# A change to a kernel

A Trainium2 kernel in Tile for eight cores. Each change is traced through the code before it is run; then its result is given, and at the end why.

## The inputs

From the reference program:

~~~python
D_MODEL = 1024
BATCH = 1
SEQ = 256
DEPTH = 2
ROPE_THETA = 500000.0
NORM_EPS = 1e-6
LN_EPS = 1e-5
Q_BLOCK = 128
N_EVEN = (DEPTH + 1) // 2
N_ODD = DEPTH // 2
A_WIDTH = D_MODEL // 2
A_QK_DIM = 64
A_HEADS = A_WIDTH // (2 * A_QK_DIM)
A_V_DIM = 2 * A_QK_DIM
A_ROT = A_QK_DIM // 4
B_WIDTH = D_MODEL // 2
B_GROUPS = 4
B_GROUP_CH = B_WIDTH // B_GROUPS
B_CHUNK = 128
EVEN_IN = 3 * A_WIDTH + 2 * B_WIDTH
C_WIDTH = D_MODEL // 2
C_WINDOWS = (2, 4, 8, 16)
C_GROUPS = len(C_WINDOWS)
C_GROUP_CH = C_WIDTH // C_GROUPS
D_HEADS = 8
D_NOPE = 64
D_ROPE = 32
D_V = 64
D_Q_RANK = 384
D_KV_RANK = 256
D_WIDTH = D_HEADS * D_V
ODD_IN = C_WIDTH + D_Q_RANK + D_KV_RANK + D_ROPE
FFN_DENSE = 2816
N_EXPERTS = 8
TOP_K = 2
FFN_EXPERT = 3584
kernel_name = "hybrid_diffattn_sgu_pool_mla_moe"
~~~

The reference program's inputs, by name, type and shape, before any split over the cores:

~~~text
x: bfloat16 [1, 256, 1024]
norm_mix_even: bfloat16 [1, 1024]
w_in_even: bfloat16 [1, 1024, 2560]
lam_q1: bfloat16 [1, 64]
lam_k1: bfloat16 [1, 64]
lam_q2: bfloat16 [1, 64]
lam_k2: bfloat16 [1, 64]
subln_g: bfloat16 [1, 128]
sgu_ln_g: bfloat16 [1, 512]
sgu_ln_b: bfloat16 [1, 512]
sgu_w: bfloat16 [1, 4, 128, 128]
sgu_b: bfloat16 [1, 4, 128]
w_out_even: bfloat16 [1, 1024, 1024]
norm_ffn_even: bfloat16 [1, 1024]
ffn_wg: bfloat16 [1, 1024, 2816]
ffn_wu: bfloat16 [1, 1024, 2816]
ffn_wd: bfloat16 [1, 2816, 1024]
norm_mix_odd: bfloat16 [1, 1024]
w_in_odd: bfloat16 [1, 1024, 1184]
pool_w: bfloat16 [1, 4, 128, 128]
pool_scale: bfloat16 [1, 512]
q_norm_g: bfloat16 [1, 384]
w_uq: bfloat16 [1, 384, 768]
kv_norm_g: bfloat16 [1, 256]
w_ukv: bfloat16 [1, 256, 1024]
w_out_odd: bfloat16 [1, 1024, 1024]
norm_ffn_odd: bfloat16 [1, 1024]
router: bfloat16 [1, 1024, 8]
moe_wg: bfloat16 [1, 8, 1024, 3584]
moe_wu: bfloat16 [1, 8, 1024, 3584]
moe_wd: bfloat16 [1, 8, 3584, 1024]
final_norm: bfloat16 [1024]
~~~

## The kernel

This version passes the check below. Parts that the changes do not touch are left out, as marked.

~~~python
import math
import ml_dtypes
import numpy as np
import concourse.bass as bass
import concourse.tile as tile
from concourse import mybir
BF = mybir.dt.bfloat16
FH = mybir.dt.float16
F32 = mybir.dt.float32
I32 = mybir.dt.int32
U32 = mybir.dt.uint32
OP = mybir.AluOpType
AF = mybir.ActivationFunctionType
AX = mybir.AxisListType
GROUPS = [list(range(8))]
ALL8 = ("core_a", "core_b", "hbm")
QUAD = ("core_a", "core_b")
NEG = -1.0e9
def input_shard_spec():
    return {
        "norm_ffn_even": (None, ALL8),
        "norm_mix_odd": (None, ALL8),
# ... lines 23 to 40 left out
def _rope(rot):
    pos = np.arange(256, dtype=np.float32)
    inv = (np.float32(500000.0) ** (-np.arange(0, rot, 2, dtype=np.float32) / np.float32(rot))).astype(np.float32)
    ang = (pos[:, None] * inv[None, :]).astype(np.float32)
    return np.cos(ang).astype(np.float32), np.sin(ang).astype(np.float32)
def _constants():
    i = np.arange(128)
    cf = {}
    cosd, sind = _rope(32)
    cosd, sind = cosd.reshape(2, 128, 16), sind.reshape(2, 128, 16)
    cf["rope"] = np.concatenate([np.concatenate([cosd[c], cosd[c], -sind[c], sind[c]], 1) for c in range(2)], 1)
    cosa, sina = _rope(16)
    pb, pf = [], []
    for r in range(8):
        g, c = r // 2, r % 2
        w = (2, 4, 8, 16)[g]
        t = np.arange(256)[:, None]
        s = (c * 128 + i)[None, :]
        cnt = np.minimum(s + 1, w)
        band = np.where((t <= s) & (t > s - w), 1.0 / cnt, 0.0) - (t == s)
        band = band.reshape(2, 128, 128).transpose(1, 0, 2).reshape(128, 256)
        kind = np.zeros((128, 2), np.float32)
        if 1 <= r < 5:
            kind[0:96, 0] = 1.0
        elif r >= 5:
            kind[0:96 if r < 7 else 64, 1] = 1.0
        pb.append(np.concatenate([band.astype(np.float16).view(ml_dtypes.bfloat16),
                                  kind.astype(ml_dtypes.bfloat16)], axis=1))
        own4 = np.where(i // 16 == r, 4.0 * (i % 16), -4096.0).astype(np.float32)
        own, oth = slice(c * 128, c * 128 + 128), slice(128 - c * 128, 256 - c * 128)
        pf.append(np.concatenate([x for q in (own, oth) for x in (cosa[q], cosa[q], -sina[q], sina[q])] + [np.full((128, 4), r, np.float32), np.repeat(own4[:, None], 2, axis=1), np.full((128, 2), 0.0 if c else NEG, np.float32),
                                                                                            np.repeat((4.0 * (i % 16)).astype(np.float32)[:, None], 2, axis=1), np.repeat((i % 4 - 1.5).astype(np.float32)[:, None], 2, axis=1)], axis=1))
    return cf, np.concatenate(pb, 0), np.concatenate(pf, 0)
class Ordered:
    def __init__(self, tc, eng):
        self._tc, self._eng = tc, eng
    def __getattr__(self, name):
        f = getattr(self._eng, name)
        def call(*a, **k):
            r = f(*a, **k)
            if hasattr(r, "ins"):
                self._tc.keep_in_program_order(r)
            return r
        return call
class Exchange:
    def __init__(self, tc, outs):
        self._cm = tc.collective(replica_groups=GROUPS, shared_outs=outs, sems=len(outs))
        self._cc = self._cm.__enter__()
        self._next = 0
    def send(self, out, in_, **pattern):
        sem = self._cc.sems[self._next]
        self._next += 1
        return sem, self._cc.remote_dma_broadcast_einops(out, in_, remote_sem=sem, **pattern), out
    def wait(self, sent):
        sem, inc, out = sent
        self._cc.wait_inc(sem, inc, acquire=[out])
    def swap(self, out, in_, **pattern):
        self.wait(self.send(out, in_, **pattern))
    def close(self):
        self._cm.__exit__(None, None, None)
def kernel(tc, ins, outs):
    nc = tc.nc
    cf, pb, pf = _constants()
    def pack(parts, dt):
        offs, o = {}, 0
        for k, v in parts.items():
            offs[k] = (o, o + v.shape[1])
            o += v.shape[1]
        return offs, np.ascontiguousarray(np.concatenate([v.astype(dt) for v in parts.values()], axis=1))
# ... lines 110 to 114 left out
    c_ = pid % 2
    g_ = pid // 2
    V, S, T = Ordered(tc, nc.vector), Ordered(tc, nc.scalar), Ordered(tc, nc.tensor)
    G = Ordered(tc, nc.gpsimd)
    Y = Ordered(tc, nc.sync)
    def load(out, in_, eng=None):
        return (eng or nc.sync).dma_start(out=out, in_=in_)
    def stream(out, in_, after=None):
        d = nc.sync.dma_start(out=out, in_=in_)
        if after is not None:
            tc.add_manual_dep(
                d.ins, after.ins.name,
                mybir.DependencyInfo(mybir.DependencyClass.Sync, mybir.DependencyReason.DATA),
                reason="keep the exchange ahead of the loads",
            )
        return d
    with tc.tile_pool(name="const", bufs=1) as kp, tc.tile_pool(name="ring", bufs=7) as wp:
        def kt(shape, dt, name):
            return kp.tile(shape, dt, name=name)
        diff = kt([128, 128], F32, "diff")
        G.iota(diff[:], pattern=[[1, 128]], base=0, channel_multiplier=-1, allow_small_or_imprecise_dtypes=True)
        iota1 = kt([128, 256], FH, "iota1")
        G.iota(iota1[:], pattern=[[1, 256]], base=1, channel_multiplier=0, allow_small_or_imprecise_dtypes=True)
# ... lines 138 to 144 left out
        V.memset(ones[:], 1.0)
        fold = kt([128, 2, 4, 2, 128], FH, "fold")
        CF = kt([128, cf_np.shape[1]], F32, "CF")
        PF = kt([128, pf.shape[1]], F32, "PF")
        ident = kt([128, 128], BF, "ident")
        identh = kt([128, 128], FH, "identh")
        lt_ = kt([128, 128], BF, "lt")
        le_ = kt([128, 128], BF, "le")
        tri = kt([128, 128], BF, "tri")
        V.tensor_scalar(out=ident[:], in0=diff[:], scalar1=0.0, scalar2=None, op0=OP.is_equal)
        V.tensor_scalar(out=identh[:], in0=diff[:], scalar1=0.0, scalar2=None, op0=OP.is_equal)
        V.tensor_scalar(out=lt_[:], in0=diff[:], scalar1=0.0, scalar2=None, op0=OP.is_gt)
        V.tensor_scalar(out=le_[:], in0=diff[:], scalar1=0.0, scalar2=None, op0=OP.is_ge)
        V.tensor_scalar(out=tri[:], in0=diff[:], scalar1=0.0, scalar2=NEG, op0=OP.is_gt, op1=OP.mult)
        consts = {"ident": ident, "identh": identh, "lt": lt_, "le": le_, "tri": tri, "iota1": iota1}
        kb = lambda n: consts[n][:]
        kf = lambda n: CF[:, cf_off[n][0]:cf_off[n][1]]
        h1T = [kt([128, 128], F32, f"h1T{c}") for c in range(2)]
        h2T = [kt([128, 128], F32, f"h2T{c}") for c in range(2)]
        with_nc = nc.allow_non_contiguous_dma(reason="small vectors")
        with_nc.__enter__()
        vecf = kt([128, 25], F32, "vecf")
        rw = kt([128, 8], BF, "rw")
        rwf = kt([128, 8], F32, "rwf")
        fg = kt([128, 256], BF, "fg")
        eps = kt([128, 1], F32, "eps")
        V.memset(eps[:], 1e-6)
        def fill(dst, n):
            for _ in range(n):
                T.matmul(dst, lhsT=fw[:, 0:128], rhs=fw[:, 0:dst.shape[-1]], start=True, stop=True, skip_group_check=True)
        def rpow(out, in_, n):
            G.tensor_tensor(out=out, in0=in_, in1=mhalf[:, 0:n], op=OP.pow)
        NCH = 7
        wgc, wuc, wdq = [None] * NCH, [None] * NCH, [None] * 4
        def slot(pool, name):
            return pool.tile([128, 8192], BF, name=name, tag="slot")
        pieces = []
        def kbytes(ap):
            return 2 * int(np.prod(ap.shape)) / 1000.0 * (1.83 if ap.shape[-1] < 256 else 1.0)
        def gu_alloc(ch):
            t = slot(wp, f"gu{ch}")
            wgc[ch] = t[:, 0:4096].rearrange("p (k f) -> p k f", k=8)
            wuc[ch] = t[:, 4096:8192].rearrange("p (k f) -> p k f", k=8)
            fs = slice(ch * 512, ch * 512 + 512)
            for dst, src in ((wgc[ch], ins["moe_wg"]), (wuc[ch], ins["moe_wu"])):
                v = src[0, 0, :, fs].rearrange("(k p) f -> p k f", p=128)
                for h in range(4):
                    pieces.append((dst[:, 2 * h:2 * h + 2, :], v[:, 2 * h:2 * h + 2, :]))
        def dn_alloc(pool, b):
            t = slot(pool, f"dn{b}")
            wdq[b] = t[:, 0:7168].rearrange("p (k d) -> p k d", k=28)
            v = ins["moe_wd"][0, 0, :, b * 256:b * 256 + 256].rearrange("(k p) d -> p k d", p=128)
            cuts = (0, 7, 14, 21, 24, 27, 28) if b == 3 else (0, 7, 14, 21, 28)
            for lo, hi in zip(cuts, cuts[1:]):
                pieces.append((wdq[b][:, lo:hi, :], v[:, lo:hi, :]))
        def window(kb_, after):
            while pieces and (kb_ is None or kb_ >= 0.5 * kbytes(pieces[0][0])):
                if kb_ is not None:
                    kb_ -= kbytes(pieces[0][0])
                stream(*pieces.pop(0), after=after)
        with tc.tile_pool(name="early", bufs=1) as ep, \
                tc.tile_pool(name="ps", bufs=7, space=bass.MemoryType.PSUM) as pp, \
                tc.tile_pool(name="psf", bufs=1, space=bass.MemoryType.PSUM) as fp:
            def et(shape, dt, name, tag=None, bufs=None):
                kw = {"tag": tag, "bufs": bufs} if tag else {}
                return ep.tile(shape, dt, name=name, **kw)
            def bank(dt=F32):
                return pp.tile([128, 512 if dt == F32 else 1024], dt, name="ps")
# ... lines 213 to 215 left out
            GP = G
# ... lines 217 to 221 left out
            load(x_own[:], ins["x"][0, bass.ds(c_ * 128, 128), :], Y)
            load(x_oth[:], ins["x"][0, bass.ds(128 - c_ * 128, 128), :], Y)
            win = et([128, 8, 640], BF, "win", tag="w10", bufs=1)
            we = ins["w_in_even"][0]
            def win_load(j):
                src = we[:, bass.ds(g_ * 128 + 512 * j, 128)]
                load(win[:, :, j * 128:j * 128 + 128], src.rearrange("(k p) f -> p k f", p=128), Y)
            def lam_load(j):
                load(rows[20 + j:21 + j, 0:64], ins[("lam_q1", "lam_k1", "lam_q2", "lam_k2")[j]][0:1, :], Y)
            win_load(4)
            load(PF[:], d_pf[bass.ds(pid * 128, 128), :], Y)
            win_load(0)
            lam_load(0)
# ... lines 235 to 244 left out
            load(rows[3:4, :], ins["sgu_b"][0, 0:1, :], GP)
            load(rows[4:12, :], ins["norm_ffn_odd"][0, :].rearrange("(k p) -> k p", p=128), GP)
            load(rows[12:16, 0:96], ins["q_norm_g"][0, :].rearrange("(k p) -> k p", p=96), GP)
            load(rows[16:18, 0:96], ins["kv_norm_g"][0, 0:192].rearrange("(k p) -> k p", p=96), GP)
            load(rows[18:19, 0:64], ins["kv_norm_g"][0:1, 192:256], GP)
            load(rows[19:20, :], ins["norm_ffn_odd"][0:1, bass.ds(pid * 128, 128)], GP)
            PB = et([128, 258], BF, "PB")
            bc = et([128, 2, 128], BF, "bc")
            sw = et([128, 128], BF, "sw")
            wo = et([128, 4, 256], BF, "wo")
            ffw = slot(wp, "ffw")
            wgu = [ffw[:, i * 2816:i * 2816 + 2816].rearrange("p (k f) -> p k f", k=8) for i in range(2)]
            load(sw[:], ins["sgu_w"][0, 0, :, :], Y)
# ... lines 258 to 269 left out
            wkv = et([96, 3, 128], BF, "wkv")
            wuqg = et([96, 4, 96], FH, "wuqg")
            wkvg = et([96, 3, 128], FH, "wkvg")
            pw = et([128, 128], BF, "pw")
            wod = et([128, 1024], BF, "wod")
            vps = et([64, 2, 25], F32, "vps")
            wo_ = ins["w_out_odd"][0]
            load(wl[:], wio[:, bass.ds((pid * 7 // 8) * 96 + 512, 96)].rearrange("(k p) f -> p k f", p=128))
            late = [
                (PB[:], d_pb[bass.ds(pid * 128, 128), :]),
                (CF[:], d_cf[:, :]),
                (wuq[:], ins["w_uq"][0].rearrange("(k p) f -> p k f", p=96)),
                (wx[:], wio[:, bass.ds(g_ * 128, 128)].rearrange("(k p) f -> p k f", p=128)),
                (wkv[:, 0:2], ins["w_ukv"][0, 0:192].rearrange("(k p) f -> p k f", p=96)),
                (wkv[0:64, 2], ins["w_ukv"][0, 192:256, :]),
                (pw[:], ins["pool_w"][0, 0, :, :]),
                (rw[:], ins["router"][0]),
                (wod[0:64].rearrange("p (g n) -> p g n", g=4), wo_[0:512, :].rearrange("(g f e) n -> f g (e n)", g=4, e=2)),
                (wod[64:128].rearrange("p (h n) -> p h n", h=8), wo_[512:1024, :].rearrange("(h f) n -> f h n", h=8)),
                (fg[:], ins["final_norm"].rearrange("(b f) -> b f", b=4).unsqueeze(0).to_broadcast([32, 4, 256])),
            ]
            for each in late[:3]:
                stream(*each)
            pieces.extend(late[3:])
            for ch in range(6):
                gu_alloc(ch)
            ident, identh = kb("ident"), kb("identh")
            ones1 = ones[:, 0:1]
            fb = fp.tile([128, 512], F32, name="fb")
            gmf = et([128, 8], F32, "gmf")
            gff = vecf[:, 4:12]
            mask_a = et([128, 128], BF, "mask_a")
            band = PB[:, 0:256].bitcast(FH).rearrange("p (j s) -> p j s", j=2)
            st = et([128, 4], F32, "st")
            rst = et([128, 4], F32, "rst")
            junk = et([128, 1024], BF, "junk")
            xT = [et([128, 8, 128], FH, f"xT{h}") for h in range(2)]
            lnr = et([128, 8, 2], F32, "lnr")
            catR = et([128, 8, 2, 128], FH, "catR", tag="big", bufs=2)
# ... lines 309 to 311 left out
            def xpose(h, xx):
                ps = bank(BF)
                for k in range(8):
                    T.transpose(ps[:, k * 128:k * 128 + 128], xx[:, k * 128:k * 128 + 128], ident)
                for k in (0, 4):
                    V.tensor_tensor(out=xT[h][:, k:k + 4], in0=ps[:, k * 128:k * 128 + 512].rearrange("p (k t) -> p k t", k=4),
                                    in1=gmf[:, k:k + 4].unsqueeze(2).to_broadcast([128, 4, 128]), op=OP.mult)
            def rstd(h, xx):
                S.activation(out=junk[:], in_=xx[:], func=AF.Square, accum_out=st[:, h:h + 1])
                V.tensor_scalar(out=st[:, 2 + h:3 + h], in0=st[:, h:h + 1], scalar1=1.0 / 1024, scalar2=1e-6, op0=OP.mult, op1=OP.add)
                rpow(rst[:, h:h + 1], st[:, 2 + h:3 + h], 1)
            def proj(dst, h, j):
                for k in range(8):
                    T.matmul(dst, lhsT=xT[h][:, k], rhs=win[:, k, j * 128:j * 128 + 128], start=k == 0, stop=k == 7)
            fill(fb[:], 3)
            pgm = bank(BF)
            T.transpose(pgm[:, 0:8], gm[:], ident[0:8, 0:8])
            V.tensor_copy(gmf[:], pgm[:, 0:8])
            xpose(0, x_own)
            rstd(0, x_own)
            xpose(1, x_oth)
            V.tensor_scalar(out=rst[:, 2:3], in0=rst[:, 0:1], scalar1=0.125, scalar2=None, op0=OP.mult)
            fill(fb[:], 1)
            rstd(1, x_oth)
            V.tensor_scalar(out=mask_a[:], in0=ones[:], scalar1=PF[:, 70:71], scalar2=None, op0=OP.mult)
            V.tensor_copy(xsl[:, bass.ds(c_, 1), :].rearrange("p a f -> p (a f)"), x_own[:, bass.ds(pid * 128, 128)])
            V.tensor_copy(xsl[:, bass.ds(1 - c_, 1), :].rearrange("p a f -> p (a f)"), x_oth[:, bass.ds(pid * 128, 128)])
            proj(p_vb[:, 0:128], 0, 4)
            gv = et([128, 128], F32, "gv")
            gu = et([128, 128], F32, "gu")
            lns = et([128, 2], F32, "lns")
            S.activation(out=gv[:], in_=p_vb[:, 0:128], func=AF.Gelu_apprx_tanh, scale=rst[:, 0:1], accum_out=lns[:, 0:1])
            S.activation(out=junk[:, 0:128], in_=gv[:], func=AF.Square, accum_out=lns[:, 1:2])
            s_ln = x1.send(lnr[:].bitcast(U32), lns[:].bitcast(U32), repeat="R p f -> S p R f")
            x1.wait(s_ln)
            def rope(dst, src, scal, C, Sn, n, half, name):
                t1 = et([128, n, 2 * half], F32, "rt" + name)
                t2 = et([128, n, 2 * half], F32, "ru" + name)
                bcst = lambda ap: ap.unsqueeze(1).to_broadcast([128, n, ap.shape[-1]])
                V.scalar_tensor_tensor(out=t1[:], in0=src, scalar=scal, in1=bcst(C), op0=OP.mult, op1=OP.mult)
                V.scalar_tensor_tensor(out=t2[:, :, 0:half], in0=src[:, :, half:], scalar=scal, in1=bcst(Sn[:, 0:half]), op0=OP.mult, op1=OP.mult)
                V.scalar_tensor_tensor(out=t2[:, :, half:], in0=src[:, :, 0:half], scalar=scal, in1=bcst(Sn[:, half:]), op0=OP.mult, op1=OP.mult)
                V.tensor_tensor(out=dst, in0=t1[:], in1=t2[:], op=OP.add)
            qkb = et([128, 3, 2, 64], FH, "qkb")
            vv = et([128, 2, 128], FH, "vv")
            pt = bank(FH)
            qkT = et([128, 384], FH, "qkT")
            def head_in(j, src, h, sc_):
                sv_ = src.rearrange("p (b d) -> p b d", d=64)
                S.activation(out=qkb[:, j, :, 16:64], in_=sv_[:, :, 16:64], func=AF.Copy, scale=rst[:, sc_:sc_ + 1])
                rope(qkb[:, j, :, 0:16], sv_[:, :, 0:16], rst[:, sc_:sc_ + 1], PF[:, 32 * h:32 * h + 16], PF[:, 32 * h + 16:32 * h + 32], 2, 8, f"a{j}")
            proj(p_q[:, 0:128], 0, 0)
# ... lines 364 to 468 left out
            for c in range(2):
                for j in range(8):
                    g, e = j // 2, j % 2
                    T.matmul(ph[c][:, 0:128], lhsT=wo[:, g, e * 128:e * 128 + 128], rhs=catR[:, 2 * g + c, e, :], start=False, stop=j == 7, skip_group_check=True)
            def send_slice(src, hT, gain, name, npiece, nfill, xch, rcv):
                snd = et([128, 260], FH, "snd" + name)
                sq = [et([128, 128], BF, f"sq{name}{c}") for c in range(2)]
                pq = bank()
                for c in range(2):
                    S.activation(out=sq[c][:], in_=src[c], func=AF.Square)
                    V.tensor_scalar(out=snd[:, c * 128:c * 128 + 128], in0=src[c], scalar1=gain, scalar2=None, op0=OP.mult)
                    T.matmul(pq[:, c:c + 1], lhsT=sq[c][:], rhs=ones1, start=True, stop=True)
                window(npiece, V.tensor_copy(snd[:, 256:260].bitcast(F32), pq[:, 0:2]))
                if hT is not None:
                    for c in range(2):
                        S.copy(out=hT[c][:], in_=src[c])
                fill(fb[:], nfill)
                xch.swap(rcv.bitcast(U32), snd[:].bitcast(U32), repeat="R p f -> S p R f")
                ss = et([128, 4], F32, "ss" + name)
                V.tensor_reduce(out=ss[:, 0:2], in_=rcv.bitcast(F32)[:, :, 128:130].rearrange("p r c -> p c r"),
                                axis=AX.X, op=OP.add)
                V.tensor_scalar(out=ss[:, 0:2], in0=ss[:, 0:2], scalar1=1.0 / 1024, scalar2=1e-6, op0=OP.mult, op1=OP.add)
                rpow(ss[:, 2:4], ss[:, 0:2], 2)
                return rcv, ss[:, 2:4], ss[:, 0:2]
# ... lines 493 to 507 left out
            def gu_mm(c, i):
                for k in range(8):
                    T.matmul(pgu[2 * c + i][:, 0:352], lhsT=r1[:, k, c * 128:c * 128 + 128], rhs=wgu[i][:, k, :], start=k == 0, stop=k == 7)
            def gu_act(c):
                sg = et([128, 352], F32, f"sg{c}")
                S.activation(out=sg[:], in_=pgu[2 * c][:, 0:352], func=AF.Silu, scale=rs1[:, c:c + 1])
                V.scalar_tensor_tensor(out=hm[c][:, 0:352], in0=pgu[2 * c + 1][:, 0:352], scalar=rs1[:, c:c + 1], in1=sg[:], op0=OP.mult, op1=OP.mult)
            def hid_t(c):
                for f in range(3):
                    T.transpose(pt3[:, c * 384 + f * 128:c * 384 + f * 128 + 128], hm[c][:, f * 128:f * 128 + 128], identh)
                V.tensor_copy(hT[:, :, c * 128:c * 128 + 128], pt3[:, c * 384:c * 384 + 384].rearrange("p (f t) -> p f t", f=3))
# ... lines 519 to 524 left out
            gu_act(1)
            fy = et([128, 8, 256], FH, "fy", tag="big", bufs=2)
            py = [pgu[0], pgu[1], bank(), None]
            pye = lambda dd, e: py[dd][:, e * 256:e * 256 + 256] if dd < 3 else pgu[2 + e][:, 0:256]
            def dn_mm(c, dd):
                for e in range(2):
                    d = 2 * dd + e
                    for f in range(3):
                        n = 128 if f < 2 else 96
                        T.matmul(pye(dd, e)[:, c * 128:c * 128 + 128], lhsT=wd[0:n, f, d * 128:d * 128 + 128],
                                 rhs=hT[0:n, f, c * 128:c * 128 + 128], start=f == 0, stop=f == 2)
            for dd in range(3):
                dn_mm(0, dd)
            hid_t(1)
            dn_mm(0, 3)
            V.tensor_scalar(out=rwf[:], in0=rw[:], scalar1=vecf[:, 19:20], scalar2=None, op0=OP.mult)
            V.tensor_tensor(out=wuqg[:], in0=wuq[:], in1=vecf[0:96, 12:16].unsqueeze(2).to_broadcast([96, 4, 96]), op=OP.mult)
            V.tensor_tensor(out=wkvg[:, 0:2], in0=wkv[:, 0:2], in1=vecf[0:96, 16:18].unsqueeze(2).to_broadcast([96, 2, 128]), op=OP.mult)
            V.tensor_scalar(out=wkvg[0:64, 2], in0=wkv[0:64, 2], scalar1=vecf[0:64, 18:19], scalar2=None, op0=OP.mult)
            for dd in range(4):
                dn_mm(1, dd)
                dst = fy[:, 2 * dd:2 * dd + 2, :].rearrange("p a t -> p (a t)")
                if dd == 3:
                    S.copy(out=fy[:, 6, :], in_=pye(3, 0))
                    i_fy = V.tensor_copy(fy[:, 7, :], pye(3, 1))
                elif dd % 2:
                    V.tensor_copy(dst, py[dd][:])
                else:
                    S.copy(out=dst, in_=py[dd][:])
            gu_alloc(6)
            window(1150, i_fy)
            S.activation(out=warm[:], in_=rst[:, 0:2], func=AF.Exp)
            fill(fb[:], 10)
            x2.swap(fr[:], fy[:], rearrange="R p S f -> S p R f")
            pf_ = [bank(), bank()]
            for c in range(2):
                for r in range(8):
                    T.matmul(pf_[c][:, 0:128], lhsT=ident, rhs=fr[:, r, c * 128:c * 128 + 128], start=r == 0, stop=r == 7)
                V.tensor_tensor(out=h2T[c][:], in0=pf_[c][:, 0:128], in1=h1T[c][:], op=OP.add)
            r2, rs2, ms2 = send_slice([h[:] for h in h2T], None, vecf[:, 1:2], "2", 1060, 12, x2, rcv2)
            pj = bank()
            for k in range(8):
                T.matmul(pj[0:96, 0:256], lhsT=wl[:, k, :], rhs=r2[:, k, 0:256], start=k == 0, stop=k == 7)
            lat = et([96, 256], FH, "lat")
            lsq = et([96, 256], BF, "lsq")
            lsn = et([128, 4], F32, "lsn")
            S.copy(out=lat[:], in_=pj[0:96, 0:256])
            V.tensor_tensor(out=lsq[:], in0=lat[:], in1=lat[:], op=OP.mult)
            pss = bank()
            for c in range(2):
                T.matmul(pss[:, 2 * c:2 * c + 2], lhsT=lsq[:, c * 128:c * 128 + 128], rhs=PB[0:96, 256:258], start=True, stop=True)
            window(2960, V.tensor_copy(lsn[:], pss[:, 0:4]))
            xc = et([128, 2, 128], FH, "xc")
            pxk = bank()
            for c in range(2):
                for k in range(8):
                    T.matmul(pxk[:, c * 128:c * 128 + 128], lhsT=r2[:, k, c * 128:c * 128 + 128], rhs=wx[:, k, :], start=k == 0, stop=k == 7)
            for c in range(2):
                S.activation(out=xc[:, c, :], in_=pxk[:, c * 128:c * 128 + 128], func=AF.Copy, scale=rs2[:, c:c + 1])
            s_l = x2.send(latR, lat[:], repeat="R p f -> S p R f")
            s_s = x2.send(lsR[:].bitcast(U32), lsn[:].bitcast(U32), repeat="R p f -> S p R f")
            x2.wait(s_l)
            x2.wait(s_s)
            x2.close()
            mr = et([128, 8, 256], FH, "mr", tag="big", bufs=2)
            r3 = kt([128, 8, 256], FH, "r3")
            lgR = kt([128, 8, 18], F32, "lgR")
            x3 = Exchange(tc, [mr[:], lgR[:].bitcast(U32), r3[:]])
            fill(fb[:], 1)
            se = et([128, 4], F32, "se")
            sl = et([128, 4], F32, "sl")
            sv = et([128, 4], F32, "sv")
            V.tensor_scalar(out=se[:, 0:2], in0=ms2, scalar1=96e-6, scalar2=None, op0=OP.mult)
            V.tensor_scalar(out=se[:, 2:4], in0=ms2, scalar1=1e-6, scalar2=None, op0=OP.mult)
            pqk = bank()
            pkv = bank()
            pkp = bank()
            for c in range(2):
                cs = slice(c * 128, c * 128 + 128)
                T.matmul(pkp[:, c * 32:c * 32 + 32], lhsT=latR[64:96, 7, cs], rhs=identh[64:96, 64:96], start=True, stop=True)
            for c in range(2):
                cs = slice(c * 128, c * 128 + 128)
                for j in range(4):
                    T.matmul(pqk[:, c * 96:c * 96 + 96], lhsT=latR[:, 1 + j, cs], rhs=wuqg[:, j, :], start=j == 0, stop=j == 3)
            for c in range(2):
                cs = slice(c * 128, c * 128 + 128)
                for j in range(3):
                    n = 96 if j < 2 else 64
                    T.matmul(pkv[:, c * 128:c * 128 + 128], lhsT=latR[0:n, 5 + j, cs], rhs=wkvg[0:n, j, :], start=j == 0, stop=j == 2)
            ss4 = et([128, 4], F32, "ss4")
            V.tensor_reduce(out=ss4[:].rearrange("p (k c) -> p c k", k=2), in_=lsR[:].rearrange("p r (c k) -> p c k r", c=2), axis=AX.X, op=OP.add)
            for o, w_ in ((0, 96.0 / 384), (2, 1.0 / 256)):
                V.scalar_tensor_tensor(out=sl[:, o:o + 2], in0=ss4[:, o:o + 2], scalar=w_, in1=se[:, o:o + 2], op0=OP.mult, op1=OP.add)
            rpow(sv[:], sl[:], 4)
            mx = et([128, 256], FH, "mx")
            pl = et([128, 128], FH, "pl")
            ppl = bank()
            for j in range(2):
                T.matmul(ppl[:, 0:128], lhsT=xc[:, j, :], rhs=band[:, j, :], start=j == 0, stop=j == 1)
            ps2 = bank()
            T.matmul(ps2[:, 0:128], lhsT=ident, rhs=kb("tri"), start=True, stop=False, skip_group_check=True)
            T.matmul(ps2[:, 256:384], lhsT=ident, rhs=kb("tri"), start=False, stop=False, skip_group_check=True)
            fill(fb[:], 1)
            qb = et([128, 2, 2, 96], FH, "qb")
            vd = et([128, 2, 64], FH, "vd")
            rr_ = et([128, 2, 2, 32], F32, "rr_")
            k1 = et([128, 2, 2, 32], F32, "k1")
            k2 = et([128, 2, 2, 32], F32, "k2")
            rtab = kf("rope").rearrange("p (c t h) -> p c t h", c=2, t=2)
            def rope2(eng, a):
                eng.tensor_tensor(out=k1[:, a], in0=rr_[:, a], in1=rtab[:, :, 0, :], op=OP.mult)
                eng.tensor_tensor(out=k2[:, a, :, 0:16], in0=rr_[:, a, :, 16:32], in1=rtab[:, :, 1, 0:16], op=OP.mult)
                eng.tensor_tensor(out=k2[:, a, :, 16:32], in0=rr_[:, a, :, 0:16], in1=rtab[:, :, 1, 16:32], op=OP.mult)
                eng.tensor_tensor(out=qb[:, a, :, 64:96], in0=k1[:, a], in1=k2[:, a], op=OP.add)
            for c in range(2):
                S.activation(out=rr_[:, 1, c, :], in_=pkp[:, c * 32:c * 32 + 32], func=AF.Copy, scale=rs2[:, c:c + 1])
            rope2(V, 1)
            S.copy(out=pl[:], in_=ppl[:, 0:128])
            poc = ppl
            for e in range(2):
                T.matmul(poc[0:64, 128 + e * 128:256 + e * 128], lhsT=pw[:].rearrange("p (f e) -> p e f", e=2)[:, e, :], rhs=pl[:],
                         start=True, stop=True, skip_group_check=True)
            for c in range(2):
                S.activation(out=rr_[:, 0, c, :], in_=pqk[:, c * 96 + 64:c * 96 + 96], func=AF.Copy, scale=sv[:, c:c + 1])
            for c in range(2):
                S.activation(out=qb[:, 0, c, 0:64], in_=pqk[:, c * 96:c * 96 + 64], func=AF.Copy, scale=sv[:, c:c + 1])
            for c in range(2):
                V.tensor_scalar(out=qb[:, 1, c, 0:64], in0=pkv[:, c * 128:c * 128 + 64], scalar1=sv[:, 2 + c:3 + c], scalar2=None, op0=OP.mult)
            rope2(V, 0)
            fill(fb[:], 4)
            pt4 = [bank(FH), bank(FH)]
            qT = et([96, 512], FH, "qT")
            for a in range(2):
                for c in range(2):
                    T.transpose(pt4[a][0:96, c * 128:c * 128 + 128], qb[:, a, c, :], identh)
            S.copy(out=qT[:, 0:256], in_=pt4[0][0:96, 0:256])
            V.tensor_copy(qT[:, 256:512], pt4[1][0:96, 0:256])
            fill(fb[:], 1)
            T.matmul(ps2[:, 0:128], lhsT=qT[:, 0:128], rhs=qT[:, 256:384], start=False, stop=False, skip_group_check=True)
            T.matmul(ps2[:, 128:384], lhsT=qT[:, 128:256], rhs=qT[:, 256:512], start=False, stop=True, skip_group_check=True)
            fill(fb[:], 6)
            nm2 = et([128, 2], F32, "nm2")
            ls2 = et([128, 2], F32, "ls2")
            rl2 = et([128, 2], F32, "rl2")
            ex2 = et([128, 384], F32, "ex2")
            pr2 = et([128, 384], FH, "pr2")
            pT2 = et([128, 384], FH, "pT2")
            spans = ((0, 128), (128, 384))
            for c, (lo, hi) in enumerate(spans):
                V.tensor_reduce(out=nm2[:, c:c + 1], in_=ps2[:, lo:hi], axis=AX.X, op=OP.max, negate=True)
                S.activation(out=ex2[:, lo:hi], in_=ps2[:, lo:hi], func=AF.Exp, bias=nm2[:, c:c + 1], scale=1.0, accum_out=ls2[:, c:c + 1])
            for e in range(2):
                S.activation(out=mx[0:64, e * 128:e * 128 + 128], in_=poc[0:64, 128 + e * 128:256 + e * 128], func=AF.Copy, scale=vps[:, e, 2:3])
            for c in range(2):
                S.activation(out=vd[:, c, :], in_=pkv[:, c * 128 + 64:c * 128 + 128], func=AF.Copy, scale=sv[:, 2 + c:3 + c])
            pt5 = [pt4[0], bank(FH)]
            for c, (lo, hi) in enumerate(spans):
                V.reciprocal(rl2[:, c:c + 1], ls2[:, c:c + 1])
                V.tensor_scalar(out=pr2[:, lo:hi], in0=ex2[:, lo:hi], scalar1=rl2[:, c:c + 1], scalar2=None, op0=OP.mult)
                for j in range(lo // 128, hi // 128):
                    T.transpose(pt5[c][:, j * 128:j * 128 + 128], pr2[:, j * 128:j * 128 + 128], identh)
            S.copy(out=pT2[:, 0:128], in_=pt5[0][:, 0:128])
            V.tensor_copy(pT2[:, 128:384], pt5[1][:, 128:384])
            po0, po1 = bank(), bank()
            fill(fb[:], 2)
            T.matmul(po0[64:128, 0:128], lhsT=vd[:, 0, :], rhs=pT2[:, 0:128], start=True, stop=True)
            S.copy(out=mx[64:128, 0:128], in_=po0[64:128, 0:128])
            T.matmul(po1[64:128, 0:128], lhsT=vd[:, 0, :], rhs=pT2[:, 128:256], start=True, stop=False)
            T.matmul(po1[64:128, 0:128], lhsT=vd[:, 1, :], rhs=pT2[:, 256:384], start=False, stop=True)
            i_mx = V.tensor_copy(mx[64:128, 128:256], po1[64:128, 0:128])
            window(1700, i_mx)
            fill(fb[:], 10)
            x3.swap(mr[:], mx[:], repeat="R p f -> S p R f")
            p3c = [[bank(), bank()] for _ in range(2)]
            h3T = [et([128, 128], F32, f"h3T{c}") for c in range(2)]
            h3b = [et([128, 128], FH, f"h3b{c}") for c in range(2)]
            sq3 = [et([128, 128], BF, f"sq3{c}") for c in range(2)]
            snd3 = et([128, 256], FH, "snd3")
            lg = et([128, 18], F32, "lg")
            pl3 = bank()
            pt6 = bank(FH)
            for c in range(2):
                for i in range(8):
                    for a in range(2):
                        hs = slice(64 * a, 64 * a + 64)
                        slot_, col = (i, c) if a else (2 * (i // 2) + c, i % 2)
                        T.matmul(p3c[a][c][:, 0:128], lhsT=wod[hs, i * 128:i * 128 + 128], rhs=mr[hs, slot_, col * 128:col * 128 + 128],
                                 start=i == 0, stop=i == 7)
            for c in range(2):
                V.tensor_tensor(out=h3T[c][:], in0=p3c[0][c][:, 0:128], in1=h2T[c][:], op=OP.add)
                V.tensor_tensor(out=h3T[c][:], in0=p3c[1][c][:, 0:128], in1=h3T[c][:], op=OP.add)
                S.activation(out=sq3[c][:], in_=h3T[c][:], func=AF.Square)
            for c in range(2):
                S.copy(out=h3b[c][:], in_=h3T[c][:])
            fill(fb[:], 2)
            for c in range(2):
                T.matmul(pl3[:, c * 9:c * 9 + 8], lhsT=h3T[c][:], rhs=rwf[:], start=True, stop=True)
                T.matmul(pl3[:, c * 9 + 8:c * 9 + 9], lhsT=sq3[c][:], rhs=ones1, start=True, stop=True)
            V.tensor_copy(lg[:], pl3[:, 0:18])
            for c in range(2):
                T.transpose(pt6[:, c * 128:c * 128 + 128], h3b[c][:], identh)
            i_s3 = V.tensor_copy(snd3[:], pt6[:, 0:256])
            window(None, i_s3)
            fill(fb[:], 9)
            s_lg = x3.send(lgR[:].bitcast(U32), lg[:].bitcast(U32), repeat="R p f -> S p R f")
            s_r3 = x3.send(r3[:], snd3[:], repeat="R p f -> S p R f")
            x3.wait(s_lg)
            rd = kt([128, 2, 9], F32, "rd")
            V.tensor_reduce(out=rd[:].rearrange("p c e -> p (c e)"),
                            in_=lgR[:].rearrange("p r x -> p x r"), axis=AX.X, op=OP.add)
            ms = kt([128, 2], F32, "ms")
            rs3 = kt([128, 2], F32, "rs3")
            V.tensor_scalar(out=ms[:], in0=rd[:, :, 8], scalar1=1.0 / 1024, scalar2=1e-6, op0=OP.mult, op1=OP.add)
            rpow(rs3[:], ms[:], 2)
            x3.wait(s_r3)
# ... lines 740 to 742 left out
            for c in range(2):
                V.max(mx8[:, c, :], rd[:, c, 0:8])
            for c in range(2):
                V.max_index(ix8[:, c, :], mx8[:, c, :], rd[:, c, 0:8])
# ... lines 747 to 764 left out
            P = [kt([128, 256], FH, f"P{c}") for c in range(2)]
# ... lines 766 to 770 left out
        with tc.tile_pool(name="late", bufs=1) as lp_, \
                tc.tile_pool(name="acc", bufs=1, space=bass.MemoryType.PSUM) as ap, \
                tc.tile_pool(name="ps2", bufs=4, space=bass.MemoryType.PSUM) as pp, \
                tc.tile_pool(name="ring2", bufs=2) as wp2:
            def lt(shape, dt, name, **kw):
                return lp_.tile(shape, dt, name=name, **kw)
            def bank(dt=F32):
                return pp.tile([128, 512 if dt == F32 else 1024], dt, name="pq")
# ... lines 779 to 786 left out
            yacc = [ap.tile([128, 512], F32, name=f"ya{d}") for d in range(4)]
# ... lines 788 to 806 left out
            PT = lt([128, 2, 2, 128], FH, "PT")
# ... lines 808 to 850 left out
            def scatter(b, ys, dst):
                for c in range(2):
                    T.matmul(pq4[2 + c][:, 0:256], lhsT=PT[:, 0, c, :], rhs=ys[:, 0, :], start=True, stop=False, skip_group_check=True)
                    T.matmul(dynh(pq4[2 + c][:, 0:256]), lhsT=PT[:, 1, c, :], rhs=dynh(ys[:, 1, :]), start=False, stop=True, skip_group_check=True)
                S.copy(out=dst[:, 0, :], in_=pq4[2][:, 0:256])
                V.tensor_copy(dst[:, 1, :], pq4[3][:, 0:256])
# ... lines 857 to 870 left out
            def rows_out(b, src):
                ysb[b] = lt([128, 2, 256], BF, "ys", bufs=2)
                S.copy(out=ysb[b][:, 0, :], in_=src[0])
                V.tensor_copy(ysb[b][:, 1, :], src[1])
            def to_rows(b, yT):
                pys = [pq4[s][:].bitcast(BF) for s in range(2)]
                for s in range(2):
                    for e in range(2):
                        T.transpose(pys[s][:, e * 128:e * 128 + 128], yT[:, e, s * 128:s * 128 + 128], kb("ident"))
                rows_out(b, [p[:, 0:256] for p in pys])
            def down_tm(lo, hi, first, last):
                for f in range(lo, hi):
                    T.matmul(yacc[0][:, 0:256], lhsT=hb[:, f, 0:128], rhs=wdq[3][:, f, :], start=f == first, stop=f == last, skip_group_check=True)
                    oo, ii = yacc[1][:, 0:256], wdq[3][:, f, :]
                    T.matmul(oo if f == first else dynh(oo), lhsT=hb[:, f, 128:256], rhs=ii if f == first else dynh(ii),
                             start=f == first, stop=f == last, skip_group_check=True)
# ... lines 887 to 937 left out
~~~

## The check

Each version is built for the chip and then run in the instruction-level simulator with its race detector on. The run must end, and the outputs must be finite and agree with the reference within bounds. A version can fail by a data race, a semaphore race, a deadlock, NaN or inf, wrong values, a read of memory that it has not written, or a refusal by the build. The simulator fills memory that was never written with NaN and refuses most reads of bytes that still belong to an earlier tile. Tile gives a tile its slot at its first write; tiles of one tag take their slots in the order in which the code first writes them, while other ready work may be reordered; a deadlock over slots is found when the kernel is built.

## Change 1, to the kernel above

~~~diff
--- before.py
+++ after.py
@@ -55,10 +55,10 @@
         g, c = r // 2, r % 2
         w = (2, 4, 8, 16)[g]
         t = np.arange(256)[:, None]
-        s = (c * 128 + i)[None, :]
-        cnt = np.minimum(s + 1, w)
-        band = np.where((t <= s) & (t > s - w), 1.0 / cnt, 0.0) - (t == s)
-        band = band.reshape(2, 128, 128).transpose(1, 0, 2).reshape(128, 256)
+        q = np.arange(256)[None, :]
+        cnt = np.minimum(q + 1, w)
+        band = np.where((t <= q) & (t > q - w), 1.0 / cnt, 0.0) - (t == q)
+        band = np.concatenate([band[0:128, 0:128], band[0:128, 128:256], band[128:256, 128:256]], axis=1)
         kind = np.zeros((128, 2), np.float32)
         if 1 <= r < 5:
             kind[0:96, 0] = 1.0
@@ -148,6 +148,7 @@
         PF = kt([128, pf.shape[1]], F32, "PF")
         ident = kt([128, 128], BF, "ident")
         identh = kt([128, 128], FH, "identh")
+        identf = kt([128, 128], F32, "identf")
         lt_ = kt([128, 128], BF, "lt")
         le_ = kt([128, 128], BF, "le")
         tri = kt([128, 128], BF, "tri")
@@ -248,7 +249,7 @@
             load(rows[16:18, 0:96], ins["kv_norm_g"][0, 0:192].rearrange("(k p) -> k p", p=96), GP)
             load(rows[18:19, 0:64], ins["kv_norm_g"][0:1, 192:256], GP)
             load(rows[19:20, :], ins["norm_ffn_odd"][0:1, bass.ds(pid * 128, 128)], GP)
-            PB = et([128, 258], BF, "PB")
+            PB = et([128, 386], BF, "PB")
             bc = et([128, 2, 128], BF, "bc")
             sw = et([128, 128], BF, "sw")
             wo = et([128, 4, 256], BF, "wo")
@@ -273,6 +274,8 @@
             pw = et([128, 128], BF, "pw")
             wod = et([128, 1024], BF, "wod")
             vps = et([64, 2, 25], F32, "vps")
+            vpc = et([64, 1], F32, "vpc")
+            pwc = et([128, 64], BF, "pwc")
             wo_ = ins["w_out_odd"][0]
             load(wl[:], wio[:, bass.ds((pid * 7 // 8) * 96 + 512, 96)].rearrange("(k p) f -> p k f", p=128))
             late = [
@@ -299,7 +302,7 @@
             gmf = et([128, 8], F32, "gmf")
             gff = vecf[:, 4:12]
             mask_a = et([128, 128], BF, "mask_a")
-            band = PB[:, 0:256].bitcast(FH).rearrange("p (j s) -> p j s", j=2)
+            band = PB[:, 0:384].bitcast(FH).rearrange("p (j s) -> p j s", j=3)
             st = et([128, 4], F32, "st")
             rst = et([128, 4], F32, "rst")
             junk = et([128, 1024], BF, "junk")
@@ -333,6 +336,7 @@
             V.tensor_scalar(out=rst[:, 2:3], in0=rst[:, 0:1], scalar1=0.125, scalar2=None, op0=OP.mult)
             fill(fb[:], 1)
             rstd(1, x_oth)
+            V.tensor_scalar(out=identf[:], in0=diff[:], scalar1=0.0, scalar2=None, op0=OP.is_equal)
             V.tensor_scalar(out=mask_a[:], in0=ones[:], scalar1=PF[:, 70:71], scalar2=None, op0=OP.mult)
             V.tensor_copy(xsl[:, bass.ds(c_, 1), :].rearrange("p a f -> p (a f)"), x_own[:, bass.ds(pid * 128, 128)])
             V.tensor_copy(xsl[:, bass.ds(1 - c_, 1), :].rearrange("p a f -> p (a f)"), x_oth[:, bass.ds(pid * 128, 128)])
@@ -537,6 +541,8 @@
                 dn_mm(0, dd)
             hid_t(1)
             dn_mm(0, 3)
+            V.tensor_copy(pwc[:].unsqueeze(1), pw[:].rearrange("p (f e) -> p e f", e=2)[:, bass.ds(c_, 1), :])
+            V.tensor_copy(vpc[:], vps[:, bass.ds(c_, 1), 2])
             V.tensor_scalar(out=rwf[:], in0=rw[:], scalar1=vecf[:, 19:20], scalar2=None, op0=OP.mult)
             V.tensor_tensor(out=wuqg[:], in0=wuq[:], in1=vecf[0:96, 12:16].unsqueeze(2).to_broadcast([96, 4, 96]), op=OP.mult)
             V.tensor_tensor(out=wkvg[:, 0:2], in0=wkv[:, 0:2], in1=vecf[0:96, 16:18].unsqueeze(2).to_broadcast([96, 2, 128]), op=OP.mult)
@@ -554,14 +560,15 @@
             gu_alloc(6)
             window(1150, i_fy)
             S.activation(out=warm[:], in_=rst[:, 0:2], func=AF.Exp)
-            fill(fb[:], 10)
+            pf_ = [bank(), bank()]
+            for c in range(2):
+                T.matmul(pf_[c][:, 0:128], lhsT=identf[:], rhs=h1T[c][:], start=True, stop=False, skip_group_check=True)
+            fill(fb[:], 9)
             x2.swap(fr[:], fy[:], rearrange="R p S f -> S p R f")
-            pf_ = [bank(), bank()]
             for c in range(2):
                 for r in range(8):
-                    T.matmul(pf_[c][:, 0:128], lhsT=ident, rhs=fr[:, r, c * 128:c * 128 + 128], start=r == 0, stop=r == 7)
-                V.tensor_tensor(out=h2T[c][:], in0=pf_[c][:, 0:128], in1=h1T[c][:], op=OP.add)
-            r2, rs2, ms2 = send_slice([h[:] for h in h2T], None, vecf[:, 1:2], "2", 1060, 12, x2, rcv2)
+                    T.matmul(pf_[c][:, 0:128], lhsT=ident, rhs=fr[:, r, c * 128:c * 128 + 128], start=False, stop=r == 7, skip_group_check=True)
+            r2, rs2, ms2 = send_slice([p[:, 0:128] for p in pf_], h2T, vecf[:, 1:2], "2", 1060, 12, x2, rcv2)
             pj = bank()
             for k in range(8):
                 T.matmul(pj[0:96, 0:256], lhsT=wl[:, k, :], rhs=r2[:, k, 0:256], start=k == 0, stop=k == 7)
@@ -572,7 +579,7 @@
             V.tensor_tensor(out=lsq[:], in0=lat[:], in1=lat[:], op=OP.mult)
             pss = bank()
             for c in range(2):
-                T.matmul(pss[:, 2 * c:2 * c + 2], lhsT=lsq[:, c * 128:c * 128 + 128], rhs=PB[0:96, 256:258], start=True, stop=True)
+                T.matmul(pss[:, 2 * c:2 * c + 2], lhsT=lsq[:, c * 128:c * 128 + 128], rhs=PB[0:96, 384:386], start=True, stop=True)
             window(2960, V.tensor_copy(lsn[:], pss[:, 0:4]))
             xc = et([128, 2, 128], FH, "xc")
             pxk = bank()
@@ -617,13 +624,13 @@
                 V.scalar_tensor_tensor(out=sl[:, o:o + 2], in0=ss4[:, o:o + 2], scalar=w_, in1=se[:, o:o + 2], op0=OP.mult, op1=OP.add)
             rpow(sv[:], sl[:], 4)
             mx = et([128, 256], FH, "mx")
-            pl = et([128, 128], FH, "pl")
+            pl = et([128, 256], FH, "pl")
             ppl = bank()
-            for j in range(2):
-                T.matmul(ppl[:, 0:128], lhsT=xc[:, j, :], rhs=band[:, j, :], start=j == 0, stop=j == 1)
-            ps2 = bank()
-            T.matmul(ps2[:, 0:128], lhsT=ident, rhs=kb("tri"), start=True, stop=False, skip_group_check=True)
-            T.matmul(ps2[:, 256:384], lhsT=ident, rhs=kb("tri"), start=False, stop=False, skip_group_check=True)
+            for j, (i, o) in enumerate(((0, 0), (0, 128), (1, 128))):
+                T.matmul(ppl[:, o:o + 128], lhsT=xc[:, i, :], rhs=band[:, j, :], start=j < 2, stop=j != 1, skip_group_check=True)
+            ps2 = [bank(), bank()]
+            T.matmul(ps2[0][:, 0:128], lhsT=ident, rhs=kb("tri"), start=True, stop=False, skip_group_check=True)
+            T.matmul(ps2[1][:, 128:256], lhsT=ident, rhs=kb("tri"), start=False, stop=False, skip_group_check=True)
             fill(fb[:], 1)
             qb = et([128, 2, 2, 96], FH, "qb")
             vd = et([128, 2, 64], FH, "vd")
@@ -639,19 +646,20 @@
             for c in range(2):
                 S.activation(out=rr_[:, 1, c, :], in_=pkp[:, c * 32:c * 32 + 32], func=AF.Copy, scale=rs2[:, c:c + 1])
             rope2(V, 1)
-            S.copy(out=pl[:], in_=ppl[:, 0:128])
+            S.copy(out=pl[:], in_=ppl[:, 0:256])
             poc = ppl
-            for e in range(2):
-                T.matmul(poc[0:64, 128 + e * 128:256 + e * 128], lhsT=pw[:].rearrange("p (f e) -> p e f", e=2)[:, e, :], rhs=pl[:],
-                         start=True, stop=True, skip_group_check=True)
+            T.matmul(poc[0:64, 256:512], lhsT=pwc[:], rhs=pl[:], start=True, stop=True, skip_group_check=True)
             for c in range(2):
                 S.activation(out=rr_[:, 0, c, :], in_=pqk[:, c * 96 + 64:c * 96 + 96], func=AF.Copy, scale=sv[:, c:c + 1])
             for c in range(2):
                 S.activation(out=qb[:, 0, c, 0:64], in_=pqk[:, c * 96:c * 96 + 64], func=AF.Copy, scale=sv[:, c:c + 1])
+            S.activation(out=mx[0:64, :], in_=poc[0:64, 256:512], func=AF.Copy, scale=vpc[:])
+            for c in range(2):
+                S.activation(out=vd[:, c, :], in_=pkv[:, c * 128 + 64:c * 128 + 128], func=AF.Copy, scale=sv[:, 2 + c:3 + c])
             for c in range(2):
                 V.tensor_scalar(out=qb[:, 1, c, 0:64], in0=pkv[:, c * 128:c * 128 + 64], scalar1=sv[:, 2 + c:3 + c], scalar2=None, op0=OP.mult)
             rope2(V, 0)
-            fill(fb[:], 4)
+            fill(fb[:], 3)
             pt4 = [bank(FH), bank(FH)]
             qT = et([96, 512], FH, "qT")
             for a in range(2):
@@ -660,8 +668,8 @@
             S.copy(out=qT[:, 0:256], in_=pt4[0][0:96, 0:256])
             V.tensor_copy(qT[:, 256:512], pt4[1][0:96, 0:256])
             fill(fb[:], 1)
-            T.matmul(ps2[:, 0:128], lhsT=qT[:, 0:128], rhs=qT[:, 256:384], start=False, stop=False, skip_group_check=True)
-            T.matmul(ps2[:, 128:384], lhsT=qT[:, 128:256], rhs=qT[:, 256:512], start=False, stop=True, skip_group_check=True)
+            T.matmul(ps2[0][:, 0:128], lhsT=qT[:, 0:128], rhs=qT[:, 256:384], start=False, stop=True, skip_group_check=True)
+            T.matmul(ps2[1][:, 0:256], lhsT=qT[:, 128:256], rhs=qT[:, 256:512], start=False, stop=True, skip_group_check=True)
             fill(fb[:], 6)
             nm2 = et([128, 2], F32, "nm2")
             ls2 = et([128, 2], F32, "ls2")
@@ -671,12 +679,8 @@
             pT2 = et([128, 384], FH, "pT2")
             spans = ((0, 128), (128, 384))
             for c, (lo, hi) in enumerate(spans):
-                V.tensor_reduce(out=nm2[:, c:c + 1], in_=ps2[:, lo:hi], axis=AX.X, op=OP.max, negate=True)
-                S.activation(out=ex2[:, lo:hi], in_=ps2[:, lo:hi], func=AF.Exp, bias=nm2[:, c:c + 1], scale=1.0, accum_out=ls2[:, c:c + 1])
-            for e in range(2):
-                S.activation(out=mx[0:64, e * 128:e * 128 + 128], in_=poc[0:64, 128 + e * 128:256 + e * 128], func=AF.Copy, scale=vps[:, e, 2:3])
-            for c in range(2):
-                S.activation(out=vd[:, c, :], in_=pkv[:, c * 128 + 64:c * 128 + 128], func=AF.Copy, scale=sv[:, 2 + c:3 + c])
+                V.tensor_reduce(out=nm2[:, c:c + 1], in_=ps2[c][:, 0:hi - lo], axis=AX.X, op=OP.max, negate=True)
+                S.activation(out=ex2[:, lo:hi], in_=ps2[c][:, 0:hi - lo], func=AF.Exp, bias=nm2[:, c:c + 1], scale=1.0, accum_out=ls2[:, c:c + 1])
             pt5 = [pt4[0], bank(FH)]
             for c, (lo, hi) in enumerate(spans):
                 V.reciprocal(rl2[:, c:c + 1], ls2[:, c:c + 1])
@@ -693,9 +697,11 @@
             T.matmul(po1[64:128, 0:128], lhsT=vd[:, 1, :], rhs=pT2[:, 256:384], start=False, stop=True)
             i_mx = V.tensor_copy(mx[64:128, 128:256], po1[64:128, 0:128])
             window(1700, i_mx)
-            fill(fb[:], 10)
+            p3c = [bank(), bank()]
+            for c in range(2):
+                T.matmul(p3c[c][:, 0:128], lhsT=identf[:], rhs=h2T[c][:], start=True, stop=False, skip_group_check=True)
+            fill(fb[:], 9)
             x3.swap(mr[:], mx[:], repeat="R p f -> S p R f")
-            p3c = [[bank(), bank()] for _ in range(2)]
             h3T = [et([128, 128], F32, f"h3T{c}") for c in range(2)]
             h3b = [et([128, 128], FH, f"h3b{c}") for c in range(2)]
             sq3 = [et([128, 128], BF, f"sq3{c}") for c in range(2)]
@@ -704,18 +710,14 @@
             pl3 = bank()
             pt6 = bank(FH)
             for c in range(2):
-                for i in range(8):
-                    for a in range(2):
-                        hs = slice(64 * a, 64 * a + 64)
-                        slot_, col = (i, c) if a else (2 * (i // 2) + c, i % 2)
-                        T.matmul(p3c[a][c][:, 0:128], lhsT=wod[hs, i * 128:i * 128 + 128], rhs=mr[hs, slot_, col * 128:col * 128 + 128],
-                                 start=i == 0, stop=i == 7)
-            for c in range(2):
-                V.tensor_tensor(out=h3T[c][:], in0=p3c[0][c][:, 0:128], in1=h2T[c][:], op=OP.add)
-                V.tensor_tensor(out=h3T[c][:], in0=p3c[1][c][:, 0:128], in1=h3T[c][:], op=OP.add)
+                for r in range(8):
+                    T.matmul(p3c[c][:, 0:128], lhsT=wod[:, r * 128:r * 128 + 128], rhs=mr[:, r, c * 128:c * 128 + 128],
+                             start=False, stop=r == 7, skip_group_check=True)
+            for c in range(2):
+                V.tensor_copy(h3T[c][:], p3c[c][:, 0:128])
                 S.activation(out=sq3[c][:], in_=h3T[c][:], func=AF.Square)
             for c in range(2):
-                S.copy(out=h3b[c][:], in_=h3T[c][:])
+                V.tensor_copy(h3b[c][:], h3T[c][:])
             fill(fb[:], 2)
             for c in range(2):
                 T.matmul(pl3[:, c * 9:c * 9 + 8], lhsT=h3T[c][:], rhs=rwf[:], start=True, stop=True)
~~~

### Trace

1. The hunks, in the diff's order.
   - `_constants`: `band` goes from 256 to 384 columns (three 128x128 blocks); `s` gives way to `q`.
   - `identf`: new [128,128] F32 const tile, 512 bytes per partition.
   - `PB`: 258 to 386 columns; `pwc` [128,64] BF and `vpc` [64,1] F32 are new; the `band` view becomes j=3.
   - `identf` is filled by V after `rstd(1, x_oth)`.
   - `pwc` and `vpc` are copied by V with index `c_`.
   - `pf_` is allocated before the `x2` swap and seeded with h1T through the PE; `send_slice` now takes PSUM sources and `h2T` as `hT`.
   - `pss` reads `PB[0:96, 384:386]`.
   - `pl` is 256 wide; `ppl` uses columns 0:256; `ps2` is split into two banks; the tri matmuls are re-addressed.
   - `poc` is one matmul into columns 256:512; the `mx` and `vd` activations move earlier; one fill matmul fewer.
   - The score matmuls and softmax reads follow the `ps2` split.
   - `p3c` becomes two banks, seeded with h2T before the `x3` swap; one K=128 matmul per rank.
   - V copies produce `h3T` and `h3b`.

2. Does the `band` table agree with its readers? Each rank's `pb` row block is 384 + 2 = 386 columns, equal to PB's shape. The blocks are (tokens 0, out 0), (0, 1), (1, 1). The loop `((0, 0), (0, 128), (1, 128))` uses band 0, 1, 2 with xc 0, 0, 1. The omitted block (1, 0) has t > q, so it is zero. The kind columns move to 384:386 and `pss` reads them there. No printed line still reads `s`, and `q` in the `pf` comprehension has its own scope. These indices are consistent.

3. The `ppl` flags: j=0 writes 0:128 with start. j=1 writes 128:256 with start, clearing the bank's bits but not the finished data in 0:128. j=2 has start=False and adds to 128:256, whose bits j=1 set. `poc` starts on 256:512; columns 0:256 keep their data for `S.copy(out=pl[:], in_=ppl[:, 0:256])`, which precedes it anyway because `pl` is its rhs. Sound.

4. Are `pwc` and `vpc` filled from written bytes? `pw` is in `late` just before `rw`, and `pieces` is popped in order, so `pw` is streamed no later than `rw`, which `rwf` reads at the same place. Selecting `bass.ds(c_, 1)` on axis e gives [128,1,64] on both sides. `vpc` is [64,1] from `vps[:, ds, 2]`; the writer of `vps` is in left-out lines, and the old code read the same column 2 later. Whether that write is traced before this earlier spot is not printed.

5. `identf` is written once, well before its first read in the `pf_` seed. It and `h1T` are both F32, as are the existing `h3T` x `rwf` operands. For each c the seed has start=True in its own bank, columns 0:128, and the eight following matmuls have start=False on the same columns, with only 0:128 set. They add to the seed. `h2T` is now written by `S.copy(out=hT[c][:], in_=src[c])` before the `p3c` seed reads it. S and V both read the same `pf_` bank; Tile serializes two engines on one bank. Closed.

6. Does `p3c` pair the right rows? The `wod[0:64]` block r = 2g+e holds output channel e of group g. Rank r = (g, c_) now sends `pwc` channel e = c_ for both token halves, so `mr[0:64, r, c*128:...]` matches block r. The `wod[64:128]` block r is head r. A K=128 product therefore sums both halves. The seeds start each bank, and later matmuls add on 0:128. Correct.

7. The slots: the tag has 7 banks. When the scores begin, the live tiles are at most pkp, pqk, pkv, ppl, ps2[0], ps2[1]: six. `pt4` needs two; by then pkp's and pqk's readers come first in program order, and the moved `mx` and `vd` activations release ppl and pkv. No printed cycle appears. Growth in SBUF is about 1.2 KiB; no full total can be formed.

8. The `ps2` flags. Formerly there was one bank: the 0:128 matmul with start=True cleared the whole bank's bits, so the next, start=False on 256:384, overwrote clear columns, and the scores into 128:256 overwrote as well. Now:
   `T.matmul(ps2[0][:, 0:128], ..., start=True, ...)`
   `T.matmul(ps2[1][:, 128:256], ..., start=False, ...)`
   `T.matmul(ps2[1][:, 0:256], ..., start=False, stop=True, ...)`.
   Does anything clear the bits in ps2[1]'s bank? `bank()` makes each a separate tile of one bank, and the PSUM page of the Trainium skill says first_mm clears only the bank it writes. No matmul into ps2[1] has start=True. The bits are those of the previous occupant.

9. Which occupant? First writes run pf_0, pf_1, pq, pj, pss, pxk, pkp, pqk, pkv, ppl, ps2[0], ps2[1]. Going round seven slots, ps2[1] follows pss. `pss` does two start=True matmuls on columns 0:2 and then 2:4; the second clears the bank and sets 2:4. The tri matmul then overwrites 128:256. The score matmul on 0:256 overwrites 0:2 and 4:128, adds rightly to 128:256, and adds to columns 2:4 on top of the old pss sums.

10. Could another slot order save it? The other candidates: pf_ leaves 0:128 set; pq leaves column 1; pj leaves 0:256 set; pxk leaves 128:256 set. The current tiles pkp, pqk, pkv, ppl and ps2[0] are still in use. Every candidate leaves set bits inside 0:256, so some accumulate onto an earlier tile's bytes happens on any of these orders. `skip_group_check=True` turns off the group check for these matmuls.

11. What follows? The accumulation needs the old contents of bytes that ps2[1] never wrote. The simulator follows written-bits and refuses a read of bytes still belonging to an earlier tile, so the score matmul (or the tri one, after pj or pxk) meets that refusal. If an accumulate were not treated as a read, the values would be finite and wrong: on ranks whose kind is set, a sum of squares would be added to the logits of keys 2 and 3, shifting the softmax of the second token block.

12. Weighing: the rest of the change traces as consistent, with `vps` timing unprinted. The missing start on ps2[1] holds on every schedule considered. The forecast is a stopped run on stale PSUM content at that bank, with wrong values as the nearest alternative.

Verdict before the run: it reads memory that it has not written, or goes out of bounds (chance of passing: 4 in 100).

### Result

The version read memory that it had not written, or went out of bounds.

~~~text
concourse.bass_interp.WorkerFailure: Worker process crashed during simulation: 2 (exit code 1), 3 (exit code 1), 4 (exit code 1), 5 (exit code 1), 6 (exit code 1), 7 (exit code 1), 8 (exit code 1)
Worker 2 raised RuntimeError: Attempt to read data for psum tensor ps_830 (id: 38) accessed memory that's potentially conflicting with
- ps_749 (line 213, id: 31)
(The other workers' errors are in this exception's `raised`, and on stderr.)
~~~

## Trying a fix

Step 9 of the trace found this fault. The message's ids 38 and 31 are seven apart, as are the `bank()` calls of `ps2[1]` and `pss` in the seven-bank pool, so worker 2's `ps_830` fits `ps2[1]` and `ps_749` (to which line 213 belongs) fits `pss`.

~~~diff
--- before.py
+++ after.py
@@ -631,5 +631,5 @@
             ps2 = [bank(), bank()]
             T.matmul(ps2[0][:, 0:128], lhsT=ident, rhs=kb("tri"), start=True, stop=False, skip_group_check=True)
-            T.matmul(ps2[1][:, 128:256], lhsT=ident, rhs=kb("tri"), start=False, stop=False, skip_group_check=True)
+            T.matmul(ps2[1][:, 128:256], lhsT=ident, rhs=kb("tri"), start=True, stop=False, skip_group_check=True)
             fill(fb[:], 1)
             qb = et([128, 2, 2, 96], FH, "qb")
~~~

The mask matmul now clears the whole bank's written-bits and sets those of columns 128:256. The score matmul then overwrites 0:128 and adds only to the mask. No tile, slot or dependency is added. The risk left is a fault that the stop hid: the seeded `p3c` banks, or rounding in the new PSUM sums. The trace found these sound, so a pass is likely. Chance of passing: 88 in 100.

The patched version passed the check.

The run confirms that a start on the first matmul into `ps2[1]` removes the refused read and that the early `vps` read passes this check; the patched version was not run on a chip. The patch cures the fault and gives up nothing of the change. "The trace found these sound" is false of rounding, which no step of the trace weighed. The other hunks passed together; none was tested alone.

## Why change 1 failed

The deciding rule comes from the Trainium skill's PSUM page: `first_mm` clears its own bank only, and a matmul without it adds where bits are set. Before the change the tri pair shared one bank, so the first one's `start=True` served the second as well. A chip would be harmed (not run): on ranks 1 to 7, whose `kind` is not all zero, the old sums would enter the logits silently.

The trace in hindsight. Steps 8 to 10 decided it. Step 7 is false in "When the scores begin, the live tiles are at most": the transposes into `pt4` come before the score matmuls, and `pt4[0]` is kept for `pt5`, so it belongs in the list; the six named are the tiles at the tri matmuls. Step 4 rested on a left-out writer of `vps`. The patched version keeps the early `vpc` copy and the bank order, which closes that doubt and the slot doubt for this check. Step 11's read refusal is confirmed; its account of wrong values was not run. Its "keys 2 and 3" needs a split by rank: ranks 1 to 4 set only the first `kind` column, so their sum would fall on key 2 alone, and ranks 5 to 7 set only the second, so theirs would fall on key 3 alone.

To carry over. When one PSUM tile is split into several banks, check that the first matmul into each new bank has `start=True`, since a start clears only its own bank. Where it has not, find which earlier tile's bits the slot may still hold: the matmul adds to old data wherever a bit is set.
